# Conv, pooling and attention trunk with a top-4 routed expert block

A Trainium2 kernel in Tile, and a series of changes to it. Each change is traced through the code, then its result is given.

`trunk` streams weights through a ring of 19 SBUF slots by DMA, with `pump` refilling a slot whenever `done` or `give` frees one. The front part builds pooling, attention and convolution branches with split-precision matmuls, merges them through sigmoid gates, and adds the output projection to `x1`. A router layer-norms `x1`, picks four of 32 experts per token and builds one-hot gather and gated scatter matrices. The expert loop gathers two experts' rows at a time, runs `up`, `swiglu` and `down` on TensorE, ScalarE and VectorE, and scatters into `acc_y`, the last pair into the `z` banks, before the last layer norm. Eight PSUM tags rotate through `bank()`, and tile dependencies and slot releases order the engines.

## The inputs

The reference program's inputs, by name, type and shape:

~~~text
x: float32 [1, 256, 1024]
mem: float32 [1, 256, 1024]
mem_ln_g: float32 [1024]
mem_ln_b: float32 [1024]
w_in: float32 [1, 1024, 5120]
b_in: float32 [1, 5120]
pool_w: float32 [1, 4, 128, 128]
pool_scale: float32 [1, 512]
pool_proj: float32 [1, 512, 1024]
conv_dw: float32 [1, 31, 512]
conv_dw_b: float32 [1, 512]
conv_ln_g: float32 [1, 512]
conv_ln_b: float32 [1, 512]
conv_pw: float32 [1, 512, 1024]
conv_pw_b: float32 [1, 1024]
w_kv: float32 [1, 1024, 1024]
attn_o: float32 [1, 512, 1024]
w_out: float32 [1, 1024, 1024]
b_out: float32 [1, 1024]
ln1_g: float32 [1, 1024]
ln1_b: float32 [1, 1024]
router_w: float32 [1, 1024, 32]
router_b: float32 [1, 32]
exp_up: float32 [1, 32, 1024, 2048]
exp_up_b: float32 [1, 32, 2048]
exp_down: float32 [1, 32, 1024, 1024]
exp_down_b: float32 [1, 32, 1024]
ln2_g: float32 [1, 1024]
ln2_b: float32 [1, 1024]
~~~

## The kernel

This version passes the check below.

~~~python
from contextlib import ExitStack
import concourse.bass as bass
import concourse.tile as tile
from concourse import mybir
from concourse._compat import with_exitstack
F32 = mybir.dt.float32
F32R = mybir.dt.float32r
BF = mybir.dt.bfloat16
I32 = mybir.dt.int32
U32 = mybir.dt.uint32
AF = mybir.ActivationFunctionType
OP = mybir.AluOpType
AX = mybir.AxisListType
D = 1024
T = 256
NT = T // 128
KT = D // 128
NE = 32
TOPK = 4
FF = 1024
SLOT = 2048
RING = 19
TAPS = 31
NF = 34
NCONT = 8
AHEAD = 3
CAP = 64
EPS = 1e-5
ALPHA = 2.0 ** 0.25
LIMIT = 7.0
SWISH = 1.702
SCALE = 128 ** -0.5
V_BIN = 0
V_PSC = 40
V_DW = 44
V_DWB = V_DW + 4 * TAPS
V_CG = V_DWB + 4
V_CB = V_CG + 4
V_PWB = V_CB + 4
V_MG = V_PWB + 8
V_MB = V_MG + 8
V_L1G = V_MB + 8
V_L1B = V_L1G + 8
V_N = V_L1B + 8
@with_exitstack
def trunk(ctx: ExitStack, tc: tile.TileContext, A, out):
    nc = tc.nc
    ctx.enter_context(tc.manual_schedule())
    fix = ctx.enter_context(tc.tile_pool(name="fix", bufs=1))
    ring = ctx.enter_context(tc.tile_pool(name="ring", bufs=1))
    wk = ctx.enter_context(tc.tile_pool(name="wk", bufs=1))
    pspool = ctx.enter_context(tc.tile_pool(name="ps", bufs=1, space=bass.MemoryType.PSUM))
    banks = [0]
    def bank(shape=(128, 512)):
        banks[0] += 1
        return pspool.tile(list(shape), F32, name=f"bank{banks[0]}", tag=f"b{banks[0] % 8}")
    free = list(range(RING))
    counter = [0]
    def take(slot, dt=F32):
        counter[0] += 1
        if isinstance(slot, str):
            return wk.tile([128, SLOT], dt, name=f"r{counter[0]}", tag=slot)
        return ring.tile([128, SLOT], dt, name=f"r{counter[0]}", tag=f"r{slot}")
    def release(slot):
        if not isinstance(slot, str):
            free.append(slot)
    plan = []
    wf = A["w_front"]
    for i in range(NF):
        plan.append(("f", i))
    for e in range(NE):
        for k in range(KT):
            plan.append(("u", e, k))
        for k in range(4):
            plan.append(("d", e, k))
    loaded = {}
    pos = [0]
    def fetch(key, slot):
        t = take(slot)
        if key[0] == "f":
            nc.sync.dma_start(t, wf[key[1]])
        elif key[0] == "u":
            nc.sync.dma_start(t, A["exp_up"][key[1], key[2] * 128:(key[2] + 1) * 128, :])
        else:
            nc.sync.dma_start(
                t.rearrange("p (k n) -> p k n", k=2),
                A["exp_down"][key[1], key[2] * 256:(key[2] + 1) * 256, :].rearrange("(k p) n -> p k n", p=128))
        return t, slot
    early = {("u", 0, 0): "Y", ("u", 0, 1): "A"}
    def pump():
        while pos[0] < len(plan):
            key = plan[pos[0]]
            if key not in early and not free:
                return
            loaded[key] = fetch(key, early[key] if key in early else free.pop(0))
            pos[0] += 1
    def weight(key):
        if key not in loaded:
            pump()
        return loaded[key][0]
    def done(key):
        release(loaded.pop(key)[1])
        pump()
    held = [free.pop() for _ in range(NCONT + 2 * AHEAD)]
    cont = {}
    def hold(name, dt=F32):
        slot = held.pop(0)
        cont[name] = slot
        return take(slot, dt)
    def drop(*names):
        for n in names:
            held.append(cont.pop(n))
    def give(*names):
        for n in names:
            free.append(cont.pop(n))
        pump()
    parts_slots = [(held.pop(), held.pop()) for _ in range(AHEAD)]
    parts = {}
    def cut(hi, lo, src, eng=None):
        nc.scalar.copy(hi, src)
        (eng or nc.vector).tensor_sub(lo, src, hi.bitcast(F32))
    nextp = [1]
    def prep():
        i = nextp[0]
        nextp[0] += 1
        raw = weight(("f", i))
        hs, ls = parts_slots[i % AHEAD]
        h, l = take(hs, F32R), take(ls, F32R)
        cut(h, l, raw, nc.gpsimd if i % 4 == 3 else None)
        parts[i] = (h, l)
        done(("f", i))
    def part(i, k):
        while nextp[0] < min(i + AHEAD, NF):
            prep()
        h, l = parts.pop(i)
        return h.rearrange("p (k n) -> p k n", k=k), l.rearrange("p (k n) -> p k n", k=k)
    def mm3(ps, a, b, first, last):
        nc.tensor.matmul(ps, a[0], b[0], start=first, stop=False)
        nc.tensor.matmul(ps, a[0], b[1], start=False, stop=False)
        nc.tensor.matmul(ps, a[1], b[0], start=False, stop=last)
    xraw = hold("xT")
    xT = xraw.rearrange("p (k t) -> p k t", k=KT)
    w0 = hold("w0")
    HALF = SLOT // 2
    xsrc = A["xT"].rearrange("p k t -> p (k t)")
    for h in range(2):
        sl = slice(h * HALF, (h + 1) * HALF)
        nc.sync.dma_start(w0[:, sl], wf[0][:, sl])
        nc.scalar.dma_start(xraw[:, sl], xsrc[:, sl])
    pos[0] = 1
    pump()
    vec = fix.tile([128, V_N], F32, name="vec")
    nc.scalar.dma_start(vec, A["vec"])
    mem = wk.tile([128, NT, D], F32, name="mem", tag="Y")
    nc.scalar.dma_start(mem, A["mem"].rearrange("(b p) d -> p b d", p=128))
    ident = fix.tile([128, 128], F32, name="ident")
    nc.scalar.dma_start(ident, A["ident"])
    tri = fix.tile([128, 128], BF, name="tri")
    ones = fix.tile([128, 128], BF, name="ones")
    sel = fix.tile([96, NE], BF, name="sel")
    onesm = fix.tile([128, 128], F32, name="onesm")
    iota_i = wk.tile([128, 4, CAP], I32, name="iota_i", tag="B")
    iota = fix.tile([128, 4, CAP], F32, name="iota")
    iota_e = fix.tile([128, NE], F32, name="iota_e")
    nc.vector.memset(onesm, 1.0 / 512)
    nc.gpsimd.iota(iota_i, pattern=[[CAP, 4], [1, CAP]], base=1, channel_multiplier=0)
    nc.gpsimd.tensor_copy(iota, iota_i)
    nc.gpsimd.memset(ones, 1.0)
    nc.gpsimd.tensor_scalar(iota_e, iota[:, 0, 0:NE], -1.0, None, op0=OP.add)
    def vcol(i):
        return vec[:, i:i + 1]
    def rsqrt_steps(y, v, t):
        nc.vector.tensor_scalar(t.bitcast(I32), v.bitcast(I32), 1, None, op0=OP.logical_shift_right)
        yield
        nc.vector.tensor_scalar(y.bitcast(I32), t.bitcast(I32), -1.0, float(0x5F3759DF), op0=OP.mult, op1=OP.add)
        yield
        for _ in range(3):
            nc.vector.tensor_mul(t, y, y)
            yield
            nc.vector.scalar_tensor_tensor(t, t, -0.5, v, op0=OP.mult, op1=OP.mult)
            yield
            nc.vector.scalar_tensor_tensor(y, t, 1.5, y, op0=OP.add, op1=OP.mult)
            yield
    def rsqrt(*a):
        for _ in rsqrt_steps(*a):
            pass
    def row_stats(srcs, name):
        st = wk.tile([128, NT, 2, 6], F32, name=name + "st")
        for b, src in enumerate(srcs):
            for n in range(2):
                nc.vector.bn_stats(st[:, b, n, :], src[:, n * 512:(n + 1) * 512])
        return finish_stats(st, name)
    def finish_stats(st, name):
        mv = wk.tile([128, NT, 2], F32, name=name + "mv")
        for b in range(NT):
            nc.vector.bn_aggr(mv[:, b, :], st[:, b])
        r = wk.tile([128, 3, NT], F32, name=name + "r")
        nc.vector.tensor_scalar(r[:, 0, :], mv[:, :, 1], EPS, None, op0=OP.add)
        rsqrt(r[:, 1, :], r[:, 0, :], r[:, 2, :])
        return [(mv[:, b, 0:1], r[:, 1, b:b + 1]) for b in range(NT)]
    xh = hold("xh", F32R)
    xl = hold("xl", F32R)
    c1 = hold("h")
    hpad = c1[:, :4 * 286].rearrange("p (c t) -> p c t", c=4)
    sgs = c1[:, 1144:1144 + 512].rearrange("p (c t) -> p c t", c=2)
    nc.vector.memset(hpad[:, :, 0:30], 0.0)
    c2 = hold("acc")
    acc = c2[:, :1024].rearrange("p (c t) -> p c t", c=4)
    sq = c2[:, 1024:].rearrange("p (c t) -> p c t", c=4)
    for h in range(2):
        sl = slice(h * HALF, (h + 1) * HALF)
        cut(xh[:, sl], xl[:, sl], xraw[:, sl])
    xs = (xh.rearrange("p (k t) -> p k t", k=KT), xl.rearrange("p (k t) -> p k t", k=KT))
    def pick(p, k, sl):
        return p[0][:, k, sl], p[1][:, k, sl]
    EV = slice(0, T)
    def cols_unit(i, act_parts, nk=KT, n=2):
        w = part(i, nk)
        out_ = []
        for j in range(0, n, 2):
            ps = bank((128, 2, T))
            for c in range(2):
                for k in range(nk):
                    mm3(ps[:, c, :], pick(w, k, slice((j + c) * 128, (j + c + 1) * 128)), pick(act_parts, k, EV),
                        k == 0, k == nk - 1)
            out_.append(ps)
        return out_
    def taps():
        for cs in ((0, 1), (2, 3)):
            for j in range(TAPS):
                for c in cs:
                    src = hpad[:, c, j:j + T]
                    w = vcol(V_DW + c * TAPS + j)
                    if j == 0:
                        nc.vector.tensor_scalar(acc[:, c, :], src, w, vcol(V_DWB + c), op0=OP.mult, op1=OP.add)
                    else:
                        nc.vector.scalar_tensor_tensor(acc[:, c, :], src, w, acc[:, c, :], op0=OP.mult, op1=OP.add)
                    yield
    conv_steps = taps()
    def conv(n):
        for _ in range(n):
            if next(conv_steps, "end") == "end":
                return
    for c in range(4):
        if c == 0:
            prep()
            w = w0.rearrange("p (k n) -> p k n", k=KT)
            ps = [bank((128, 2, T)) for _ in range(2)]
            for k in range(KT):
                for j in range(2):
                    nc.tensor.matmul(ps[j][:, 0, :], w[:, k, j * 128:(j + 1) * 128], xT[:, k, :], start=k == 0,
                                     stop=k == KT - 1)
            pa, pg = ps[0][:, 0, :], ps[1][:, 0, :]
            prep()
        else:
            ps, = cols_unit(c, xs)
            pa, pg = ps[:, 0, :], ps[:, 1, :]
        if c == 0:
            mr = row_stats([mem[:, b, :] for b in range(NT)], "m")
            for b, (m, r) in enumerate(mr):
                nc.vector.tensor_scalar(mem[:, b, :], mem[:, b, :], m, r, op0=OP.subtract, op1=OP.mult)
        sg = sgs[:, c % 2, :]
        nc.scalar.activation(sg, pg, AF.Sigmoid, bias=vcol(V_BIN + 8 + c))
        nc.vector.scalar_tensor_tensor(hpad[:, c, 30:286], pa, vcol(V_BIN + 4 + c), sg, op0=OP.add,
                                       op1=OP.mult)
        if c > 0:
            conv(8 if c < 3 else 4)
    drop("xT", "w0")
    mraw = wk.tile([128, SLOT], F32, name="memT", tag="D")
    memT = mraw.rearrange("p (k m) -> p k m", k=KT)
    mh, ml = hold("mh", F32R), hold("ml", F32R)
    for i in range(4):
        ps = bank((128, 2, T))
        for c in range(2):
            k = 2 * i + c
            for b in range(NT):
                nc.tensor.transpose(ps[:, c, b * 128:(b + 1) * 128], mem[:, b, k * 128:(k + 1) * 128], ident)
        for c in range(2):
            k = 2 * i + c
            nc.scalar.activation(memT[:, k, :], ps[:, c, :], AF.Identity, bias=vcol(V_MB + k), scale=vcol(V_MG + k))
        cut(mh[:, i * 512:(i + 1) * 512], ml[:, i * 512:(i + 1) * 512], mraw[:, i * 512:(i + 1) * 512])
    ms = (mh.rearrange("p (k m) -> p k m", k=KT), ml.rearrange("p (k m) -> p k m", k=KT))
    x1 = fix.tile([128, NT, D], F32, name="x1")
    nc.gpsimd.dma_start(x1, A["x"].rearrange("(b p) d -> p b d", p=128))
    row = wk.tile([1, D], F32, name="row", tag="B")
    nc.gpsimd.dma_start(row, A["rows1"][:, 1])
    rw = fix.tile([128, KT, NE], F32, name="rw")
    nc.gpsimd.dma_start(rw, A["router_w"].rearrange("(k p) e -> p k e", p=128))
    rb = fix.tile([128, NE], F32, name="rb")
    nc.gpsimd.dma_start(rb, bass.AP(tensor=A["router_b"].tensor, offset=A["router_b"].offset, ap=[[0, 128], [1, NE]]))
    cons = fix.tile([128, 128 + NE], F32, name="cons")
    nc.gpsimd.dma_start(cons, A["cons"])
    bout = wk.tile([128, D], F32, name="bout", tag="A")
    nc.gpsimd.dma_start(bout, bass.AP(tensor=A["rows1"].tensor, offset=A["rows1"].offset, ap=[[0, 128], [1, D]]))
    ratio = fix.tile([128, 4, 16], F32, name="ratio")
    nc.gpsimd.dma_start(ratio, A["ratio"])
    u = hold("u")[:, :1088].rearrange("p (g t) -> p g t", g=4)
    sums = wk.tile([128, SLOT], F32, name="sums", tag="D")
    sa = sums[:, :1088].rearrange("p (g t) -> p g t", g=4)
    sb = sums[:, 1088:1904].rearrange("p (g t) -> p g t", g=3)
    nc.vector.memset(u[:, :, 0:16], 0.0)
    for i in range(2):
        ps, = cols_unit(4 + i, xs)
        for c in range(2):
            g = 2 * i + c
            nc.scalar.activation(u[:, g, 16:272], ps[:, c, :], AF.Identity, bias=vcol(V_BIN + g))
        conv(6 if i else 2)
    for b in range(NT):
        nc.gpsimd.tensor_scalar(x1[:, b, :], x1[:, b, :], ALPHA, 0.0, op0=OP.mult, op1=OP.add)
        nc.gpsimd.tensor_add(x1[:, b, :], x1[:, b, :], bout)
    pw = wk.tile([128, 4, 128], F32, name="pw", tag="A")
    nc.gpsimd.dma_start(pw, A["pool_w"].rearrange("g c d -> c g d"))
    c7 = hold("qk")
    qT = c7[:, :1024].rearrange("p (h t) -> p h t", h=4)
    kT = c7[:, 1024:].rearrange("p (h t) -> p h t", h=4)
    for i in range(2):
        ps, = cols_unit(6 + i, xs)
        for c in range(2):
            h = 2 * i + c
            nc.scalar.activation(qT[:, h, :], ps[:, c, :], AF.Identity, bias=vcol(V_BIN + 12 + h))
        if i == 0:
            src = u
            for l in range(1, 5):
                g0 = l - 1
                s0 = 2 ** l if l < 4 else 16
                st = 2 ** (l - 1)
                dst = sa[:, g0:] if l % 2 else sb[:, l - 2:]
                src = src[:, 1:] if l > 1 else src
                nc.vector.tensor_add(dst[:, :, s0:272], src[:, :, s0:272], src[:, :, s0 - st:272 - st])
                src = dst
            for g in range(4):
                win = sa[:, g] if g % 2 == 0 else sb[:, g - 1]
                nc.vector.tensor_mul(win[:, 16:32], win[:, 16:32], ratio[:, g, :])
                nc.vector.scalar_tensor_tensor(u[:, g, 16:272], win[:, 16:272], 0.5 ** (g + 1), u[:, g, 16:272],
                                               op0=OP.mult, op1=OP.subtract)
        else:
            conv(6)
    def y_parts(src, name):
        t = hold(name, F32R)
        cut(t[:, :1024], t[:, 1024:], src)
        return t[:, :1024].rearrange("p (k t) -> p k t", k=4), t[:, 1024:].rearrange("p (k t) -> p k t", k=4)
    for i in range(2):
        ps, = cols_unit(8 + i, ms)
        nc.scalar.copy(kT[:, 2 * i:2 * i + 2, :], ps)
        conv(8)
    for i in range(2):
        ps = bank((128, 2, T))
        for c in range(2):
            g = 2 * i + c
            nc.tensor.matmul(ps[:, c, :], pw[:, g, :], u[:, g, 16:272], start=True, stop=True)
        for c in range(2):
            g = 2 * i + c
            nc.scalar.mul(sq[:, g, :], ps[:, c, :], vcol(V_PSC + g))
    drop("u")
    c8 = hold("v")
    v = c8[:, :1024].rearrange("p (b n) -> p b n", b=2)
    yattn = c8[:, 1024:].rearrange("p (h t) -> p h t", h=4)
    for i in range(2):
        w = part(10 + i, KT)
        ps = bank((128, 2, T))
        for b in range(2):
            for k in range(KT):
                mm3(ps[:, b, :], pick(ms, k, slice(b * 128, (b + 1) * 128)), pick(w, k, EV), k == 0, k == KT - 1)
        nc.scalar.copy(v[:, :, i * 256:(i + 1) * 256], ps)
        conv(8)
    drop("mh", "ml")
    yps = y_parts(c2[:, 1024:], "yp")
    ps = bank()
    for k in range(KT):
        nc.tensor.matmul(ps[:, 0:NE], vcol(V_L1B + k).to_broadcast([128, 128]), rw[:, k, :], start=k == 0,
                         stop=k == KT - 1)
    nc.vector.tensor_add(rb, ps[:, 0:NE], rb)
    conv(0)
    for k in range(KT):
        nc.gpsimd.tensor_scalar(rw[:, k, :], rw[:, k, :], vcol(V_L1G + k), 0.0, op0=OP.mult, op1=OP.add)
    mxs = wk.tile([128, 4, 2, 2], F32, name="mxs")
    prob = hold("prob").rearrange("p (h b m) -> p h b m", h=4, b=2)
    for h in range(4):
        ps = bank((128, 2, T))
        for b in range(NT):
            nc.tensor.matmul(ps[:, b, :], qT[:, h, b * 128:(b + 1) * 128], kT[:, h, :], start=True, stop=True)
        mx = mxs[:, h]
        nc.vector.tensor_reduce(mx[:, 0, :], ps, axis=AX.X, op=OP.max)
        nc.vector.tensor_scalar(mx[:, 0, :], mx[:, 0, :], -SCALE, None, op0=OP.mult)
        for b in range(NT):
            nc.scalar.activation(prob[:, h, b, :], ps[:, b, :], AF.Exp, bias=mx[:, 0, b:b + 1], scale=SCALE,
                                 accum_out=mx[:, 1, b:b + 1])
    nc.vector.reciprocal(mxs[:, :, 1, :], mxs[:, :, 1, :])
    for h in range(4):
        for b in range(NT):
            nc.vector.tensor_scalar(prob[:, h, b, :], prob[:, h, b, :], mxs[:, h, 1, b:b + 1], None, op0=OP.mult)
    drop("qk")
    conv(4)
    nc.gpsimd.tensor_copy(tri, cons[:, 0:128])
    nc.gpsimd.tensor_copy(sel, cons[:96, 128:])
    ebias = fix.tile([96, 3 * FF], BF, name="ebias")
    ebc = wk.tile([128, SLOT], F32, name="ebc", tag="D")
    eraw = ebc[:, 0:512]
    eres = ebc[:, 512:1024]
    eparts = ebc[:, 1024:1792].bitcast(BF).rearrange("p (s n) -> p s n", s=3)
    def bias_parts(n, q0):
        p = n * NE
        nc.gpsimd.dma_start(eraw[:p], A["ebias"][q0 * NE:(q0 + n) * NE])
        yield
        nc.gpsimd.tensor_copy(eparts[:p, 0], eraw[:p])
        nc.gpsimd.tensor_sub(eres[:p], eraw[:p], eparts[:p, 0])
        nc.gpsimd.tensor_copy(eparts[:p, 1], eres[:p])
        nc.gpsimd.tensor_sub(eraw[:p], eres[:p], eparts[:p, 1])
        nc.gpsimd.tensor_copy(eparts[:p, 2], eraw[:p])
        for s in range(3):
            for q in range(n):
                nc.sync.dma_start(ebias[s * NE:(s + 1) * NE, (q0 + q) * 512:(q0 + q + 1) * 512],
                                    eparts[q * NE:(q + 1) * NE, s])
    csn = fix.tile([128, NE], F32, name="csn")
    ps = bank()
    for k in range(KT):
        nc.tensor.matmul(ps[:, 0:NE], onesm, rw[:, k, :], start=k == 0, stop=k == KT - 1)
    nc.vector.tensor_scalar(csn, ps[:, 0:NE], 512.0, None, op0=OP.mult)
    def gates(base, idx, tile_, steps):
        for i in range(4):
            ps, = cols_unit(idx + i, xs)
            for c in range(2):
                m = 2 * i + c
                nc.scalar.activation(tile_[:, m, :], ps[:, c, :], AF.Sigmoid, bias=vcol(V_BIN + base + m))
            conv(steps)
    merged_raw = hold("merged")
    merged = merged_raw.rearrange("p (k t) -> p k t", k=KT)
    def project(idx, y, gate, first, bias, then=None):
        for j in range(2):
            for i, ps in enumerate(cols_unit(idx + j, y, 4, 4)):
                m0 = 4 * j + 2 * i
                mm = slice(m0, m0 + 2)
                if bias:
                    for c in range(2):
                        nc.vector.scalar_tensor_tensor(gate[:, m0 + c, :], ps[:, c, :], vcol(V_PWB + m0 + c),
                                                       gate[:, m0 + c, :], op0=OP.add, op1=OP.mult)
                else:
                    nc.vector.tensor_mul(gate[:, mm, :], ps, gate[:, mm, :])
                if not first:
                    nc.vector.tensor_add(merged[:, mm, :], merged[:, mm, :], gate[:, mm, :])
            if then:
                then(j)
    bp = bias_parts(4, 0)
    next(bp)
    gates(16, 12, merged, 9)
    next(bp, None)
    bp = bias_parts(2, 4)
    next(bp)
    project(16, yps, merged, True, False)
    drop("yp")
    pTs = wk.tile([128, 2, 2, T], F32, name="pTs", tag="A")
    def prob_t(h):
        ps = bank((128, 2, T))
        for m in range(2):
            for b in range(NT):
                nc.tensor.transpose(ps[:, m, b * 128:(b + 1) * 128], prob[:, h, b, m * 128:(m + 1) * 128], ident)
        nc.scalar.copy(pTs[:, h % 2], ps)
    prob_t(0)
    for h in range(4):
        if h < 3:
            prob_t(h + 1)
        ps = bank((128, 2, T))
        for m in range(2):
            nc.tensor.matmul(ps[:, 0, :], v[:, m, h * 128:(h + 1) * 128], pTs[:, h % 2, m, :], start=m == 0,
                             stop=m == 1)
        nc.vector.tensor_copy(yattn[:, h, :], ps[:, 0, :])
    yas = y_parts(c8[:, 1024:], "ya")
    drop("prob")
    give("v")
    ga = hold("g1").rearrange("p (k t) -> p k t", k=KT)
    gates(32, 18, ga, 9)
    conv(200)
    next(bp, None)
    pm = bank((128, 2, T))
    for c in range(4):
        nc.tensor.matmul(pm[:, 0, :], onesm, acc[:, c, :], start=c == 0, stop=c == 3)
    for c in range(4):
        nc.vector.tensor_sub(acc[:, c, :], acc[:, c, :], pm[:, 0, :])
        nc.scalar.activation(sq[:, c, :], acc[:, c, :], AF.Square)
    project(22, yas, ga, False, False)
    drop("ya", "g1")
    var = c1[:, 0:T]
    rstd = c1[:, T:2 * T]
    scr = c1[:, 2 * T:3 * T]
    ycs = []
    def norm_steps():
        ps = bank((128, 2, T))
        for c in range(4):
            nc.tensor.matmul(ps[:, 0, :], onesm, sq[:, c, :], start=c == 0, stop=c == 3)
        nc.vector.tensor_scalar(var, ps[:, 0, :], EPS, None, op0=OP.add)
        yield
        yield from rsqrt_steps(rstd, var, scr)
        yield
        for c in range(4):
            nc.vector.tensor_mul(acc[:, c, :], acc[:, c, :], rstd)
            yield
        for c in range(4):
            nc.scalar.activation(sq[:, c, :], acc[:, c, :], AF.Sigmoid, bias=vcol(V_CB + c), scale=vcol(V_CG + c))
            nc.vector.tensor_scalar(acc[:, c, :], acc[:, c, :], vcol(V_CG + c), vcol(V_CB + c), op0=OP.mult,
                                    op1=OP.add)
            yield
        for c in range(4):
            nc.vector.tensor_mul(acc[:, c, :], acc[:, c, :], sq[:, c, :])
            yield
        drop("h")
        ycs.extend(y_parts(c2[:, :1024], "yc"))
    conv_steps = norm_steps()
    gb1 = hold("gb1").rearrange("p (r d) -> p r d", r=2)
    nc.gpsimd.partition_broadcast(gb1[:, 0, :], row, channels=128)
    row_b = wk.tile([1, D], F32, name="row_b", tag="B")
    nc.gpsimd.dma_start(row_b, A["rows1"][:, 2])
    nc.gpsimd.partition_broadcast(gb1[:, 1, :], row_b, channels=128)
    gc = hold("g2").rearrange("p (k t) -> p k t", k=KT)
    gates(24, 24, gc, 10)
    conv(200)
    drop("xh", "xl")
    give("acc")
    gh_, gl_ = hold("gh", F32R), hold("gl", F32R)
    def merged_parts(j):
        for i in (2 * j, 2 * j + 1):
            sl = slice(i * 512, (i + 1) * 512)
            cut(gh_[:, sl], gl_[:, sl], merged_raw[:, sl])
    project(28, ycs, gc, False, True, merged_parts)
    drop("yc", "g2")
    give("merged")
    gs = (gh_.rearrange("p (k t) -> p k t", k=KT), gl_.rearrange("p (k t) -> p k t", k=KT))
    free.extend(held)
    held.clear()
    pump()
    lt = wk.tile([128, NT, 128], F32, name="lt", tag="B")
    x1T = wk.tile([128, KT, T], F32, name="x1T", tag="D")
    rt = fix.tile([128, 640], F32, name="rt")
    lg = rt[:, 0:64].rearrange("p (b e) -> p b e", b=2)
    slot = rt[:, 64:128].rearrange("p (b e) -> p b e", b=2)
    gate = rt[:, 128:192].rearrange("p (b e) -> p b e", b=2)
    maskf = rt[:, 192:256].rearrange("p (b e) -> p b e", b=2)
    hot = rt[:, 256:512].rearrange("p (b k e) -> p b k e", b=2, k=TOPK)
    top = rt[:, 512:528].rearrange("p (b k) -> p b k", b=2)
    idx = rt[:, 528:544].bitcast(U32).rearrange("p (b k) -> p b k", b=2)
    idf = rt[:, 544:552].rearrange("p (b k) -> p b k", b=2)
    w4 = rt[:, 552:560].rearrange("p (b k) -> p b k", b=2)
    sm = rt[:, 560:562]
    ng = rt[:, 562:564]
    maskb = fix.tile([128, 2, NE], BF, name="maskb")
    po = [[bank() for _ in range(2)] for _ in range(NT)]
    def w_out(w, i, b, n):
        for k in range(2):
            mm3(po[b][n], pick(gs, 2 * i + k, slice(b * 128, (b + 1) * 128)),
                pick(w, k, slice(n * 512, (n + 1) * 512)), i == 0 and k == 0, i == 3 and k == 1)
    def both(*gens):
        gens = list(gens)
        while gens:
            gens = [g for g in gens if next(g, "end") != "end"]
    st = wk.tile([128, NT, 2, 6], F32, name="l1st")
    mv = wk.tile([128, NT, 2], F32, name="l1mv")
    r1 = wk.tile([128, NT, 4], F32, name="l1r")
    def residual(b, n):
        half = x1[:, b, n * 512:(n + 1) * 512]
        nc.vector.tensor_add(half, po[b][n], half)
        nc.vector.bn_stats(st[:, b, n, :], half)
    def turn(b, i):
        ps = bank((128, 4, 128))
        for k in range(4):
            nc.tensor.transpose(ps[:, k, :], x1[:, b, (4 * i + k) * 128:(4 * i + k + 1) * 128], ident)
        nc.scalar.copy(x1T[:, 4 * i:4 * i + 4, b * 128:(b + 1) * 128], ps)
    def row_norm(b):
        nc.vector.bn_aggr(mv[:, b, :], st[:, b])
        yield
        nc.vector.tensor_scalar(r1[:, b, 0:1], mv[:, b, 1:2], EPS, None, op0=OP.add)
        yield
        yield from rsqrt_steps(r1[:, b, 1:2], r1[:, b, 0:1], r1[:, b, 2:3])
        nc.vector.scalar_tensor_tensor(r1[:, b, 3:4], mv[:, b, 0:1], -1.0, r1[:, b, 1:2], op0=OP.mult, op1=OP.mult)
        yield
        nc.vector.scalar_tensor_tensor(lg[:, b, :], csn, r1[:, b, 3:4], rb, op0=OP.mult, op1=OP.add)
    def normed(b):
        for n in range(2):
            half = x1[:, b, n * 512:(n + 1) * 512]
            nc.scalar.activation(half, half, AF.Identity, bias=r1[:, b, 3:4], scale=r1[:, b, 1:2])
    def logits(b):
        ps = bank()
        for k in range(KT):
            g = k % 4
            nc.tensor.matmul(ps[g * NE:(g + 1) * NE, 0:128], rw[:, k, :], x1T[:, k, b * 128:(b + 1) * 128],
                             start=k < 4, stop=k >= 4)
        nc.scalar.copy(lt[:, b, :], ps[:, 0:128])
        ps = bank()
        nc.tensor.matmul(ps[:, 0:NE], lt[:, b, :], cons[:, 128:], start=True, stop=True)
        return ps
    def chosen(b, ps):
        nc.vector.scalar_tensor_tensor(lg[:, b, :], ps[:, 0:NE], r1[:, b, 1:2], lg[:, b, :], op0=OP.mult, op1=OP.add)
        yield
        nc.vector.max(top[:, b, :], lg[:, b, :])
        yield
        nc.vector.max_index(idx[:, b, :], top[:, b, :], lg[:, b, :])
        yield
        nc.vector.tensor_tensor(hot[:, b], iota_e[:, None, :].to_broadcast([128, TOPK, NE]),
                                idx[:, b, 0:TOPK, None].to_broadcast([128, TOPK, NE]), op=OP.is_equal)
        yield
        with nc.allow_low_precision(reason="at most one of the four terms is 1, the others are 0"):
            nc.vector.tensor_reduce(maskb[:, b, :], hot[:, b].rearrange("p k e -> p e k"), axis=AX.X, op=OP.add)
    for i in range(2):
        w = part(30 + i, 2)
        for b in range(NT):
            for n in range(2):
                w_out(w, i, b, n)
    ws = [part(32, 2), part(33, 2)]
    for b in range(NT):
        for n in range(2):
            for i in range(2):
                w_out(ws[i], 2 + i, b, n)
            residual(b, n)
            if (b, n) == (0, 1):
                both(row_norm(0))
            if (b, n) == (1, 0):
                for i in range(2):
                    turn(0, i)
    give("gh", "gl")
    for hs, ls in parts_slots:
        free.extend((hs, ls))
    pump()
    turn(1, 0)
    ps0 = logits(0)
    turn(1, 1)
    ps1 = logits(1)
    both(row_norm(1), chosen(0, ps0))
    for b in range(NT):
        normed(b)
    ps = bank()
    nc.tensor.matmul(ps[:, 0:32], tri, maskb[:, 0, :], start=True, stop=True)
    both(chosen(1, ps1))
    nc.tensor.matmul(ps[:, 32:64], ones, maskb[:, 0, :], start=True, stop=False)
    nc.tensor.matmul(ps[:, 32:64], tri, maskb[:, 1, :], start=False, stop=True)
    nc.tensor.matmul(ps[:, 64:96], ones, maskb[:, 0, :], start=True, stop=False)
    nc.tensor.matmul(ps[:, 64:96], ones, maskb[:, 1, :], start=False, stop=True)
    nc.vector.scalar_tensor_tensor(slot, ps[:, 0:64].rearrange("p (b e) -> p b e", b=2), 1.0, maskb, op0=OP.add,
                                   op1=OP.mult)
    cnt = fix.tile([1, NE], I32, name="cnt")
    ps_r = ps
    def late_router():
        nc.vector.tensor_scalar(ng, top[:, :, 0], -1.0, None, op0=OP.mult)
        for b in range(NT):
            nc.scalar.activation(w4[:, b, :], top[:, b, 0:TOPK], AF.Exp, bias=ng[:, b:b + 1],
                                 accum_out=sm[:, b:b + 1])
        nc.vector.reciprocal(sm, sm)
        for b in range(NT):
            nc.vector.tensor_scalar(w4[:, b, :], w4[:, b, :], sm[:, b:b + 1], None, op0=OP.mult)
            nc.vector.tensor_tensor(hot[:, b], hot[:, b], w4[:, b, :, None].to_broadcast([128, TOPK, NE]), op=OP.mult)
            nc.vector.tensor_reduce(gate[:, b, :], hot[:, b].rearrange("p k e -> p e k"), axis=AX.X, op=OP.add)
    def residual_rows():
        acc_y = wk.tile([128, NT, D], F32, name="acc_y", tag="Y")
        for b in range(NT):
            nc.gpsimd.tensor_mul(acc_y[:, b, :], x1[:, b, :], gb1[:, 0, :])
            nc.gpsimd.tensor_add(acc_y[:, b, :], acc_y[:, b, :], gb1[:, 1, :])
            nc.gpsimd.tensor_scalar(acc_y[:, b, :], acc_y[:, b, :], ALPHA, 0.0, op0=OP.mult, op1=OP.add)
        return acc_y
    gd = wk.tile([128, SLOT], F32, name="gd", tag="A")
    gl = gd[:, :1024].rearrange("p (i n) -> p i n", i=2)
    dsb = gd[:, 1024:]
    xg = wk.tile([128, KT, 2, CAP], F32, name="xg", tag="B")
    wd_ = wk.tile([128, SLOT], F32, name="wd_", tag="D")
    sg = wd_[:, 0:512]
    act = wd_[:, 512:1024]
    actT = wd_[:, 1024:1536].rearrange("p (c j) -> p c j", c=4)
    gt = wd_[:, 1536:1792]
    actTo = fix.tile([128, 4, 128], F32, name="actTo")
    oh = fix.tile([128, 2, 2, CAP], F32, name="oh")
    gh = fix.tile([128, 2, 2, CAP], F32, name="gh")
    accs = []
    def hots(e):
        io = iota[:, 0, None, :].to_broadcast([128, 2, CAP])
        for b in range(NT):
            nc.vector.tensor_tensor(oh[:, b], io, slot[:, b, e:e + 2, None].to_broadcast([128, 2, CAP]),
                                    op=OP.is_equal)
    def gated(e):
        io = iota[:, 0, None, :].to_broadcast([128, 2, CAP])
        for b in range(NT):
            for s in range(2):
                nc.vector.tensor_scalar(gh[:, b, s], iota[:, 0], slot[:, b, e + s:e + s + 1],
                                        gate[:, b, e + s:e + s + 1], op0=OP.is_equal, op1=OP.mult)
    def rows_of(dst, ps, k):
        nc.scalar.activation(dst, ps, AF.Identity, bias=vcol(V_L1B + k), scale=vcol(V_L1G + k))
    def gather():
        for i in range(2):
            ps = bank((128, 4, 2 * CAP))
            for c in range(4):
                k = 4 * i + c
                for b in range(NT):
                    nc.tensor.matmul(ps[:, c, :], x1[:, b, k * 128:(k + 1) * 128], oh[:, b], start=b == 0,
                                     stop=b == 1)
            for c in range(4):
                rows_of(xg[:, 4 * i + c].rearrange("p s j -> p (s j)"), ps[:, c, :], 4 * i + c)
    def gate_t(dst):
        ps = bank()
        for b in range(NT):
            nc.tensor.transpose(ps[:, b * 128:(b + 1) * 128], gh[:, b], ident)
        nc.scalar.copy(dst, ps[:, 0:T])
    def up(e, rows, last=True):
        psg, psl = bank(), bank()
        bias = sel[:, e:e + 1].to_broadcast([96, CAP])
        outs = [(p[h * 64:h * 64 + 64], (2 * i + h) * 512) for i, p in enumerate((psg, psl)) for h in range(2)]
        for o, n in outs:
            nc.tensor.matmul(o, bias, ebias[:, n:n + 512], start=True, stop=False)
        for k in range(KT):
            w = weight(("u", e, k))
            for o, n in outs:
                nc.tensor.matmul(o, rows(k), w[:, n:n + 512], start=False, stop=k == KT - 1)
            if last:
                done(("u", e, k))
        return psg, psl
    def swiglu(psg, psl):
        nc.vector.tensor_scalar(gl[:, 0], psg, LIMIT, None, op0=OP.min)
        nc.scalar.activation(sg, gl[:, 0], AF.Sigmoid, scale=SWISH)
        nc.vector.tensor_scalar(gl[:, 1], psl, LIMIT, -LIMIT, op0=OP.min, op1=OP.max)
        nc.vector.scalar_tensor_tensor(gl[:, 1], gl[:, 1], 1.0, gl[:, 0], op0=OP.add, op1=OP.mult)
        nc.vector.tensor_mul(act, gl[:, 1], sg)
    def act_t(actT):
        ps = bank((128, 4, 128))
        for c in range(4):
            nc.tensor.transpose(ps[:, c, :], act[:, c * 128:(c + 1) * 128], ident)
        nc.scalar.copy(actT, ps)
    def down(e, actT, last=True):
        psd = bank()
        bias = sel[:, e:e + 1].to_broadcast([96, CAP])
        for h in range(2):
            nc.tensor.matmul(psd[h * 64:h * 64 + 64], bias, ebias[:, 2048 + h * 512:2560 + h * 512], start=True,
                             stop=False)
        for k in range(KT):
            w = weight(("d", e, k // 2)).rearrange("p (k n) -> p k n", k=2)
            for h in range(2):
                nc.tensor.matmul(psd[h * 64:h * 64 + 64], actT[:, k % 4, (k // 4) * 64:(k // 4) * 64 + 64],
                                 w[:, k % 2, h * 512:(h + 1) * 512], start=False, stop=k == KT - 1)
            if last and k % 2:
                done(("d", e, k // 2))
        return psd
    def add(ps, b, h):
        y = accs[0][:, b, h * 512:(h + 1) * 512]
        nc.vector.tensor_add(y, ps, y)
    def scatter():
        for b in range(NT):
            for h in range(2):
                ps = bank()
                nc.tensor.matmul(ps, gt[:, b * 128:(b + 1) * 128], dsb[:, h * 512:(h + 1) * 512], start=True,
                                 stop=True)
                add(ps, b, h)
    xo = sg.rearrange("p (k j) -> p k j", k=KT)
    def more_rows(e, blk, n):
        io = iota[:, blk, None, :].to_broadcast([128, 2, CAP])
        for b in range(NT):
            nc.vector.tensor_scalar(oh[:, b], io, slot[:, b, e:e + 1], None, op0=OP.is_equal)
        for i in range(2):
            ps = bank((128, 4, 2 * CAP))
            for c in range(4):
                k = 4 * i + c
                for b in range(NT):
                    nc.tensor.matmul(ps[:, c, :], x1[:, b, k * 128:(k + 1) * 128], oh[:, b], start=b == 0,
                                     stop=b == 1)
            for c in range(4):
                rows_of(xo[:, 4 * i + c, 0:n], ps[:, c, 0:n], 4 * i + c)
    def more_up(e, blk):
        more_rows(e, blk, CAP)
        ps2 = up(e, lambda k: xo[:, k, :], False)
        swiglu(*ps2)
        act_t(actTo)
    def more_down(e, blk):
        for b in range(NT):
            nc.vector.tensor_scalar(gh[:, b], iota[:, blk, None, :].to_broadcast([128, 2, CAP]), slot[:, b, e:e + 1],
                                    gate[:, b, e:e + 1], op0=OP.is_equal, op1=OP.mult)
        go = gl[:, 1, 0:T]
        gate_t(go)
        psd = down(e, actTo, False)
        nc.scalar.copy(gl[:, 0], psd)
        for b in range(NT):
            for h in range(2):
                ps = bank()
                nc.tensor.matmul(ps, go[h * 64:h * 64 + 64, b * 128:(b + 1) * 128], gl[h * 64:h * 64 + 64, 0],
                                 start=True, stop=True)
                add(ps, b, h)
    def few_up(e):
        more_rows(e, 1, 32)
        psu = bank()
        bias = sel[:, e:e + 1].to_broadcast([96, 32])
        for j in range(4):
            nc.tensor.matmul(psu[j * 32:j * 32 + 32], bias, ebias[:, j * 512:(j + 1) * 512], start=True, stop=False,
                             tile_position=(0, j * 32))
        for k in range(KT):
            w = weight(("u", e, k))
            for j in range(4):
                nc.tensor.matmul(psu[j * 32:j * 32 + 32], xo[:, k, 0:32], w[:, j * 512:(j + 1) * 512], start=False,
                                 stop=k == KT - 1, tile_position=(0, j * 32))
        g, l = gl[0:64, 0], gl[0:64, 1]
        nc.vector.tensor_scalar(g, psu[0:64], LIMIT, None, op0=OP.min)
        nc.scalar.activation(sg[0:64], g, AF.Sigmoid, scale=SWISH)
        nc.vector.tensor_scalar(l, psu[64:128], LIMIT, -LIMIT, op0=OP.min, op1=OP.max)
        nc.vector.scalar_tensor_tensor(l, l, 1.0, g, op0=OP.add, op1=OP.mult)
        nc.vector.tensor_mul(act[0:64], l, sg[0:64])
        ps = bank((128, 4, 64))
        for c in range(4):
            nc.tensor.transpose(ps[:, c, :], act[0:64, c * 128:(c + 1) * 128], ident[0:64, 0:64])
        nc.scalar.copy(actTo[:, :, 0:64], ps)
    def few_down(e):
        gx = act.rearrange("p (n b q) -> p n b q", n=2, b=2)
        nc.vector.memset(act, 0.0)
        io = iota[:, 1, None, 0:32].to_broadcast([128, 2, 32])
        for h in range(2):
            for b in range(NT):
                nc.vector.tensor_scalar(gx[:, h, b].rearrange("p (i n j) -> p i n j", i=2, n=2)[:, :, h, :], io,
                                        slot[:, b, e:e + 1], gate[:, b, e:e + 1], op0=OP.is_equal, op1=OP.mult)
        ps = bank((128, 2, T))
        for h in range(2):
            for b in range(NT):
                nc.tensor.transpose(ps[:, h, b * 128:(b + 1) * 128], gx[:, h, b], ident)
        go = gl[:, 1].rearrange("p (h t) -> p h t", h=2)
        nc.scalar.copy(go, ps)
        psd = bank()
        bias = sel[:, e:e + 1].to_broadcast([96, 32])
        for h in range(2):
            nc.tensor.matmul(psd[h * 32:h * 32 + 32], bias, ebias[:, 2048 + h * 512:2560 + h * 512], start=True,
                             stop=False, tile_position=(0, h * 32))
        for c in range(4):
            for i in range(2):
                k = 4 * i + c
                w = weight(("d", e, k // 2)).rearrange("p (k n) -> p k n", k=2)
                for h in range(2):
                    q = (2 * i + h) * 32
                    nc.tensor.matmul(psd[q:q + 32], actTo[:, c, i * 32:i * 32 + 32],
                                     w[:, k % 2, h * 512:(h + 1) * 512], start=i == 1 and c == 0, stop=c == 3,
                                     tile_position=(0, q))
        nc.scalar.copy(gl[:, 0], psd)
        for b in range(NT):
            for h in range(2):
                ps = bank()
                nc.tensor.matmul(ps, go[:, h, b * 128:(b + 1) * 128], gl[:, 0], start=True, stop=True)
                add(ps, b, h)
    def more(e, blk):
        more_up(e, blk)
        more_down(e, blk)
    def far(n, e):
        with tc.If(n > 2 * CAP):
            more(e, 2)
            with tc.If(n > 3 * CAP):
                more(e, 3)
    def count(e):
        return nc.values_load(cnt[0:1, e:e + 1], min_val=0, max_val=T)
    def load_ring(key):
        loaded[key] = fetch(key, free.pop(0))
    def overflow(e):
        n = count(e)
        with tc.If(n > CAP, preferred_fallthrough_block=False):
            if e == 0:
                for k in range(KT):
                    load_ring(("u", e, k))
                for k in range(4):
                    load_ring(("d", e, k))
            with tc.If(n > CAP + 32) as many:
                more(e, 1)
                far(n, e)
            with many.Else():
                few_up(e)
                few_down(e)
            if e == 0:
                for k in range(KT):
                    free.append(loaded.pop(("u", e, k))[1])
                for k in range(4):
                    free.append(loaded.pop(("d", e, k))[1])
    hots(0)
    gather()
    for e in range(NE):
        par = e % 2
        n = None
        if e == NE - 1:
            r2 = take(free.pop(0))[0:1].rearrange("p (r d) -> p r d", r=2)
            nc.scalar.dma_start(r2, A["rows2"])
            gb = take(free.pop(0)).rearrange("p (r d) -> p r d", r=2)
            for r in range(2):
                nc.gpsimd.partition_broadcast(gb[:, r, :], r2[:, r, :], channels=128)
        if e > 0:
            n = count(e)
            with tc.If(n > CAP, preferred_fallthrough_block=False):
                with tc.If(n > CAP + 32) as many:
                    far(n, e)
                    more_up(e, 1)
                with many.Else():
                    few_up(e)
            if par and e < NE - 1:
                hots(e + 1)
            elif not par:
                gated(e)
        if e == 0:
            late_router()
            gated(e)
        ps2 = up(e, lambda k: xg[:, k, par, :])
        if e == 0:
            nc.vector.tensor_copy(cnt, ps_r[0:1, 64:96])
        swiglu(*ps2)
        if e == 0:
            acc_y = residual_rows()
            accs.append(acc_y)
            give("gb1")
            act_t(actT)
            gate_t(gt)
        else:
            if par == 0:
                scatter()
                gate_t(gt)
            elif e < NE - 1:
                gather()
            act_t(actT)
        if n is not None:
            with tc.If(n > CAP, preferred_fallthrough_block=False):
                with tc.If(n > CAP + 32) as many:
                    more_down(e, 1)
                with many.Else():
                    few_down(e)
        if e == NE - 1:
            overflow(0)
            z = [[bank() for h in range(2)] for b in range(NT)]
            for b in range(NT):
                for h in range(2):
                    nc.tensor.matmul(z[b][h], ident, acc_y[:, b, h * 512:(h + 1) * 512], start=True, stop=False)
        psd = down(e, actT)
        for h in range(2):
            nc.scalar.copy(dsb[par * 64:par * 64 + 64, h * 512:(h + 1) * 512], psd[h * 64:h * 64 + 64])
    st = wk.tile([128, NT, 2, 6], F32, name="l2st")
    for b in range(NT):
        for h in range(2):
            nc.tensor.matmul(z[b][h], gt[:, b * 128:(b + 1) * 128], dsb[:, h * 512:(h + 1) * 512], start=False,
                             stop=True)
            nc.vector.bn_stats(st[:, b, h, :], z[b][h])
    for b, (m, r) in enumerate(finish_stats(st, "l2")):
        for h in range(2):
            sl = slice(h * 512, (h + 1) * 512)
            y = acc_y[:, b, sl]
            nc.vector.scalar_tensor_tensor(y, z[b][h], m, gb[:, 0, sl], op0=OP.subtract, op1=OP.mult)
            nc.vector.scalar_tensor_tensor(y, y, r, gb[:, 1, sl], op0=OP.mult, op1=OP.add)
            nc.sync.dma_start(out[b * 128:(b + 1) * 128, sl], y)
def kernel(**inputs):
    import numpy as np
    import concourse.bacc as bacc
    from concourse.bass_utils import run_bass_kernel_spmd
    I = {k: np.asarray(v) for k, v in inputs.items()}
    w_in, w_kv = I["w_in"][0], I["w_kv"][0]
    def cols(w, *starts):
        w = np.concatenate([w[:, s:s + 128] for s in starts], axis=1)
        return w.reshape(KT, 128, 256).transpose(1, 0, 2).reshape(128, SLOT)
    def krows(w):
        return [w[i * 256:(i + 1) * 256].reshape(2, 128, D).transpose(1, 0, 2).reshape(128, SLOT)
                for i in range(w.shape[0] // 256)]
    def halves(w):
        return [w[:, i * 512:(i + 1) * 512].reshape(4, 128, 512).transpose(1, 0, 2).reshape(128, SLOT)
                for i in range(2)]
    def run_of(w, base, n):
        return [cols(w, base + 256 * i, base + 256 * i + 128) for i in range(n)]
    wf = [cols(w_in, 512 + 128 * c, 1024 + 128 * c) for c in range(4)]
    wf += run_of(w_in, 0, 2) + run_of(w_in, 1536, 2) + run_of(w_kv, 0, 4)
    wf += run_of(w_in, 2048, 4) + halves(I["pool_proj"][0])
    wf += run_of(w_in, 4096, 4) + halves(I["attn_o"][0])
    wf += run_of(w_in, 3072, 4) + halves(I["conv_pw"][0])
    wf += krows(I["w_out"][0])
    def per_part(v):
        return v.reshape(-1, 128).T
    dw = I["conv_dw"][0].reshape(TAPS, 4, 128).transpose(2, 1, 0).reshape(128, 4 * TAPS)
    vec = np.concatenate([per_part(I["b_in"][0]), per_part(I["pool_scale"][0]), dw, per_part(I["conv_dw_b"][0]),
                          per_part(I["conv_ln_g"][0]), per_part(I["conv_ln_b"][0]), per_part(I["conv_pw_b"][0]),
                          per_part(I["mem_ln_g"]), per_part(I["mem_ln_b"]),
                          per_part(I["ln1_g"][0]), per_part(I["ln1_b"][0])], axis=1)
    eb = np.concatenate([I["exp_up_b"][0], I["exp_down_b"][0]], axis=1)
    eye = np.eye(128, dtype=np.float32)
    cons = np.zeros((128, 128 + NE), np.float32)
    cons[:, :128] = np.triu(np.ones((128, 128), np.float32), 1)
    for s in range(4):
        cons[s * NE:(s + 1) * NE, 128:] = np.eye(NE, dtype=np.float32)
    ratio = np.ones((128, 4, 16), np.float32)
    for g in range(4):
        w = 2 ** (g + 1)
        for t in range(w):
            ratio[:, g, t] = w / min(t + 1, w)
    x = I["x"][0]
    ins = {
        "x": x, "xT": x.T.reshape(KT, 128, T).transpose(1, 0, 2), "mem": I["mem"][0], "w_front": np.stack(wf),
        "vec": vec, "pool_w": I["pool_w"][0],
        "rows1": np.stack([I["b_out"][0], I["ln1_g"][0], I["ln1_b"][0]])[None],
        "rows2": np.stack([I["ln2_g"][0], I["ln2_b"][0]])[None],
        "router_w": I["router_w"][0], "router_b": I["router_b"][0],
        "ebias": eb.reshape(NE, 6, 512).transpose(1, 0, 2).reshape(6 * NE, 512),
        "exp_up": I["exp_up"][0], "exp_down": I["exp_down"][0], "ident": eye, "cons": cons, "ratio": ratio,
    }
    nc = bacc.Bacc("TRN2", target_bir_lowering=False, num_devices=1)
    arrays, aps = {}, {}
    for name, a in ins.items():
        a = np.ascontiguousarray(a)
        arrays[f"in_{name}_dram"] = a
        aps[name] = nc.dram_tensor(f"in_{name}_dram", a.shape, mybir.dt.from_np(a.dtype), kind="ExternalInput").ap()
    out = nc.dram_tensor("out_0_dram", (T, D), F32, kind="ExternalOutput").ap()
    with tile.TileContext(nc) as tc:
        trunk(tc, aps, out)
    r = run_bass_kernel_spmd(nc, [arrays], core_ids=[0])
    return r.results[0]["out_0_dram"].reshape(1, T, D)
~~~

## The check

Each version is built for the chip and then run in the instruction-level simulator with its race detector on. The run must end, and the outputs must be finite and agree with the reference within bounds. A version can fail by a data race (a PSUM bank conflict among them), a semaphore race, a deadlock, NaN or inf, wrong values, a read of memory that it has not written, or a refusal by the build. The simulator fills memory that was never written with NaN and refuses most reads of bytes that still belong to an earlier tile. Tile gives a tile its slot at its first write; tiles of one tag take their slots in the order in which the code first writes them, while other ready work may be reordered; a deadlock over slots is found when the kernel is built.

## Change 1, to the kernel above

~~~diff
--- before.py
+++ after.py
@@ -415,7 +415,7 @@
     ps = bank()
     for k in range(KT):
         nc.tensor.matmul(ps[:, 0:NE], onesm, rw[:, k, :], start=k == 0, stop=k == KT - 1)
-    nc.vector.tensor_scalar(csn, ps[:, 0:NE], 512.0, None, op0=OP.mult)
+    nc.vector.tensor_scalar(csn, ps[:, 0:NE], -512.0, None, op0=OP.mult)
     def gates(base, idx, tile_, steps):
         for i in range(4):
             ps, = cols_unit(idx + i, xs)
~~~

The change flips the scale that turns the `onesm`-by-`rw` column mean product into `csn` from 512.0 to -512.0. Two things are to be checked: whether `csn`, multiplied by `r1[:, b, 3:4]` in `row_norm`, adds to `lg` the mean correction with the sign that `chosen` needs, and whether every reader of `csn` expects the sign that it now carries.

`onesm` holds 1/512, so the eight matmuls leave on every partition the column sum S of the gain-scaled `rw`, divided by 512. Multiplying by -512.0 makes `csn` equal to -S. `row_norm` sets `r1[:, b, 3:4]` to mean times -1.0 times rstd, which is -m·r, and then `lg` to `csn` times that plus `rb`. The two minus signs cancel, and `lg` starts as +m·r·S + `rb`. `chosen` adds r times the product of raw `x1` and `rw`, since `turn` and `logits` come before `normed`. The layer norm needs r·(x·rw) - m·r·S + `rb`, so each logit is off by 2·m·r·S.

The only reader of `csn` is that `scalar_tensor_tensor` in `row_norm`, and it expects +S because its other factor already carries the minus.

S differs from expert to expert, so the error is no common shift of a token's 32 logits. `nc.vector.max` and `nc.vector.max_index` rank shifted logits, and `late_router` takes its softmax over them. Tokens receive wrong experts and wrong weights, and the output values are wrong.

Verdict: it gives wrong values.

Result: the version gave wrong values.

~~~text
output 0 (1, 256, 1024): relative error 5.129e-02 (under 2e-2 is asked for); farthest at (0, 242, 996): -8.270766258239746 for -4.24040412902832
~~~

## Change 2, to the kernel above

~~~diff
--- before.py
+++ after.py
@@ -411,11 +411,6 @@
             for q in range(n):
                 nc.sync.dma_start(ebias[s * NE:(s + 1) * NE, (q0 + q) * 512:(q0 + q + 1) * 512],
                                     eparts[q * NE:(q + 1) * NE, s])
-    csn = fix.tile([128, NE], F32, name="csn")
-    ps = bank()
-    for k in range(KT):
-        nc.tensor.matmul(ps[:, 0:NE], onesm, rw[:, k, :], start=k == 0, stop=k == KT - 1)
-    nc.vector.tensor_scalar(csn, ps[:, 0:NE], 512.0, None, op0=OP.mult)
     def gates(base, idx, tile_, steps):
         for i in range(4):
             ps, = cols_unit(idx + i, xs)
@@ -543,39 +538,31 @@
     ng = rt[:, 562:564]
     maskb = fix.tile([128, 2, NE], BF, name="maskb")
     po = [[bank() for _ in range(2)] for _ in range(NT)]
-    def w_out(w, i, b, n):
-        for k in range(2):
-            mm3(po[b][n], pick(gs, 2 * i + k, slice(b * 128, (b + 1) * 128)),
-                pick(w, k, slice(n * 512, (n + 1) * 512)), i == 0 and k == 0, i == 3 and k == 1)
-    def both(*gens):
-        gens = list(gens)
-        while gens:
-            gens = [g for g in gens if next(g, "end") != "end"]
+    for i in range(4):
+        w = part(30 + i, 2)
+        for b in range(NT):
+            for n in range(2):
+                for k in range(2):
+                    mm3(po[b][n], pick(gs, 2 * i + k, slice(b * 128, (b + 1) * 128)),
+                        pick(w, k, slice(n * 512, (n + 1) * 512)), i == 0 and k == 0, i == 3 and k == 1)
+    give("gh", "gl")
+    for hs, ls in parts_slots:
+        free.extend((hs, ls))
+    pump()
     st = wk.tile([128, NT, 2, 6], F32, name="l1st")
-    mv = wk.tile([128, NT, 2], F32, name="l1mv")
-    r1 = wk.tile([128, NT, 4], F32, name="l1r")
-    def residual(b, n):
-        half = x1[:, b, n * 512:(n + 1) * 512]
-        nc.vector.tensor_add(half, po[b][n], half)
-        nc.vector.bn_stats(st[:, b, n, :], half)
-    def turn(b, i):
-        ps = bank((128, 4, 128))
-        for k in range(4):
-            nc.tensor.transpose(ps[:, k, :], x1[:, b, (4 * i + k) * 128:(4 * i + k + 1) * 128], ident)
-        nc.scalar.copy(x1T[:, 4 * i:4 * i + 4, b * 128:(b + 1) * 128], ps)
-    def row_norm(b):
-        nc.vector.bn_aggr(mv[:, b, :], st[:, b])
-        yield
-        nc.vector.tensor_scalar(r1[:, b, 0:1], mv[:, b, 1:2], EPS, None, op0=OP.add)
-        yield
-        yield from rsqrt_steps(r1[:, b, 1:2], r1[:, b, 0:1], r1[:, b, 2:3])
-        nc.vector.scalar_tensor_tensor(r1[:, b, 3:4], mv[:, b, 0:1], -1.0, r1[:, b, 1:2], op0=OP.mult, op1=OP.mult)
-        yield
-        nc.vector.scalar_tensor_tensor(lg[:, b, :], csn, r1[:, b, 3:4], rb, op0=OP.mult, op1=OP.add)
-    def normed(b):
+    for b in range(NT):
         for n in range(2):
             half = x1[:, b, n * 512:(n + 1) * 512]
-            nc.scalar.activation(half, half, AF.Identity, bias=r1[:, b, 3:4], scale=r1[:, b, 1:2])
+            nc.vector.tensor_add(half, po[b][n], half)
+            nc.vector.bn_stats(st[:, b, n, :], half)
+    for b, (m, r) in enumerate(finish_stats(st, "l1")):
+        nc.vector.tensor_scalar(x1[:, b, :], x1[:, b, :], m, r, op0=OP.subtract, op1=OP.mult)
+    for b in range(NT):
+        for i in range(2):
+            ps = bank((128, 4, 128))
+            for k in range(4):
+                nc.tensor.transpose(ps[:, k, :], x1[:, b, (4 * i + k) * 128:(4 * i + k + 1) * 128], ident)
+            (nc.vector.tensor_copy if i else nc.scalar.copy)(x1T[:, 4 * i:4 * i + 4, b * 128:(b + 1) * 128], ps)
     def logits(b):
         ps = bank()
         for k in range(KT):
@@ -585,49 +572,17 @@
         nc.scalar.copy(lt[:, b, :], ps[:, 0:128])
         ps = bank()
         nc.tensor.matmul(ps[:, 0:NE], lt[:, b, :], cons[:, 128:], start=True, stop=True)
-        return ps
-    def chosen(b, ps):
-        nc.vector.scalar_tensor_tensor(lg[:, b, :], ps[:, 0:NE], r1[:, b, 1:2], lg[:, b, :], op0=OP.mult, op1=OP.add)
-        yield
+        nc.vector.tensor_add(lg[:, b, :], ps[:, 0:NE], rb)
         nc.vector.max(top[:, b, :], lg[:, b, :])
-        yield
         nc.vector.max_index(idx[:, b, :], top[:, b, :], lg[:, b, :])
-        yield
         nc.vector.tensor_tensor(hot[:, b], iota_e[:, None, :].to_broadcast([128, TOPK, NE]),
                                 idx[:, b, 0:TOPK, None].to_broadcast([128, TOPK, NE]), op=OP.is_equal)
-        yield
         with nc.allow_low_precision(reason="at most one of the four terms is 1, the others are 0"):
             nc.vector.tensor_reduce(maskb[:, b, :], hot[:, b].rearrange("p k e -> p e k"), axis=AX.X, op=OP.add)
-    for i in range(2):
-        w = part(30 + i, 2)
-        for b in range(NT):
-            for n in range(2):
-                w_out(w, i, b, n)
-    ws = [part(32, 2), part(33, 2)]
     for b in range(NT):
-        for n in range(2):
-            for i in range(2):
-                w_out(ws[i], 2 + i, b, n)
-            residual(b, n)
-            if (b, n) == (0, 1):
-                both(row_norm(0))
-            if (b, n) == (1, 0):
-                for i in range(2):
-                    turn(0, i)
-    give("gh", "gl")
-    for hs, ls in parts_slots:
-        free.extend((hs, ls))
-    pump()
-    turn(1, 0)
-    ps0 = logits(0)
-    turn(1, 1)
-    ps1 = logits(1)
-    both(row_norm(1), chosen(0, ps0))
-    for b in range(NT):
-        normed(b)
+        logits(b)
     ps = bank()
     nc.tensor.matmul(ps[:, 0:32], tri, maskb[:, 0, :], start=True, stop=True)
-    both(chosen(1, ps1))
     nc.tensor.matmul(ps[:, 32:64], ones, maskb[:, 0, :], start=True, stop=False)
     nc.tensor.matmul(ps[:, 32:64], tri, maskb[:, 1, :], start=False, stop=True)
     nc.tensor.matmul(ps[:, 64:96], ones, maskb[:, 0, :], start=True, stop=False)
@@ -646,7 +601,6 @@
             nc.vector.tensor_scalar(w4[:, b, :], w4[:, b, :], sm[:, b:b + 1], None, op0=OP.mult)
             nc.vector.tensor_tensor(hot[:, b], hot[:, b], w4[:, b, :, None].to_broadcast([128, TOPK, NE]), op=OP.mult)
             nc.vector.tensor_reduce(gate[:, b, :], hot[:, b].rearrange("p k e -> p e k"), axis=AX.X, op=OP.add)
-    def residual_rows():
         acc_y = wk.tile([128, NT, D], F32, name="acc_y", tag="Y")
         for b in range(NT):
             nc.gpsimd.tensor_mul(acc_y[:, b, :], x1[:, b, :], gb1[:, 0, :])
@@ -885,16 +839,14 @@
                 hots(e + 1)
             elif not par:
                 gated(e)
-        if e == 0:
-            late_router()
-            gated(e)
         ps2 = up(e, lambda k: xg[:, k, par, :])
         if e == 0:
             nc.vector.tensor_copy(cnt, ps_r[0:1, 64:96])
         swiglu(*ps2)
         if e == 0:
-            acc_y = residual_rows()
+            acc_y = late_router()
             accs.append(acc_y)
+            gated(e)
             give("gb1")
             act_t(actT)
             gate_t(gt)
~~~

The change normalises `x1` before its transposes and the router matmuls, drops `csn`, and folds `residual_rows` into a `late_router` called after `swiglu`. Two things are to be checked: whether `logits` on the normalised `x1T` with `rw` and `rb` gives the router's full affine result, and whether `gate`, `gh` and `acc_y` are each written before their first reader and after slot `Y` is free.

`rb` first receives the product of the `V_L1B` columns with the raw `rw`, added to the router bias; the GpSimd loop then scales `rw[:, k, :]` by `V_L1G`. `x1` is normalised in place by `tensor_scalar` with `m` and `r` before any transpose reads it. `logits` thus computes normalised x times (g·W) plus (b·W + bias), the whole affine result. Its four partial sums start at `k < 4` on partitions 0, 32, 64 and 96. By the Trainium skill's PSUM page a start flag clears one bank by the quadrants written, so the four do not disturb each other, and `cons[:, 128:]` adds them up.

At `e == 0`, `late_router` writes `gate`, then `gated(e)` writes `gh`, then `gate_t(gt)` reads it. Every other reader of `gate` comes in a later iteration of the expert loop. `acc_y` takes slot `Y` after `mem` and weight `("u", 0, 0)`. The last reads of that weight are the `k == 0` matmuls of `up`, which precede `late_router` in the code. `gb1` is given back only after `acc_y` has used it, and `accs` is filled before any `add`.

Verdict: it passes the check.

Result: the version passed the check.

## Change 3, on top of change 2

~~~diff
--- before.py
+++ after.py
@@ -839,6 +839,9 @@
                 hots(e + 1)
             elif not par:
                 gated(e)
+        if e == 0:
+            late_router()
+            gated(e)
         ps2 = up(e, lambda k: xg[:, k, par, :])
         if e == 0:
             nc.vector.tensor_copy(cnt, ps_r[0:1, 64:96])
~~~

The change adds a call of `late_router()` and one of `gated(e)` ahead of `up` at expert 0, keeping the later pair. Two things are to be checked: whether slot `Y` is finished with weight `("u", 0, 0)` when each `acc_y` is first written, and whether `hot` still holds plain one-hot rows each time `late_router` multiplies it by `w4`.

`early` puts weight `("u", 0, 0)` in slot `Y`, and `up` reads it in its `k == 0` matmuls, after the new call. The first `acc_y` is first written by `nc.gpsimd.tensor_mul`, which waits for the slot's release and so for those four matmuls. TensorE needs no result of that GpSimd work, so `up` proceeds and no circle forms. The second `acc_y` follows the first in `Y`, computes the same rows from `x1` and `gb1`, and is the one that `accs` holds. This place is in order.

`hot` is filled with one-hot rows by the `is_equal` in `chosen`'s counterpart inside `logits`, and no line refills it. The first `late_router` multiplies it in place by `w4`, giving the softmax weight w. The second rebuilds the same `w4` from `top`, but multiplies a `hot` that already holds w, so `hot` and the reduced `gate` become w². A token with four equal weights gets 0.0625 per expert where 0.25 is due.

The second `gated(e)` puts w² in `gh`, and all later experts read the same `gate`. Every expert contribution is scaled wrongly.

Verdict: it gives wrong values.

Result: the version gave wrong values.

~~~text
output 0 (1, 256, 1024): relative error 1.656e-01 (under 2e-2 is asked for); farthest at (0, 58, 888): -0.48431098461151123 for 6.294654369354248
~~~
